# A change to a kernel

A Trainium2 kernel in Tile. Each change is traced through the code before it is run; then its result is given, and at the end why.

## The inputs

From the reference program:

~~~python
D_MODEL = 1024
BATCH = 1
SEQ = 1024
DEPTH = 1
CHUNK = 64
CONV_WIDTH = 512
CONV_GROUPS = 8
CONV_TAPS = 3
N_HEADS = 8
HEAD_DIM = 64
ATTN_WIDTH = N_HEADS * HEAD_DIM
D_FF = 4 * D_MODEL
Q_BLOCK = 128
N_MOD = 6
EPS = 1e-6
IN_COLS = 3 * CONV_WIDTH + 3 * ATTN_WIDTH + 2 * D_MODEL
kernel_name = "hybrid_shortconv_stickbreaking_block"
_drawn_inputs = setup_inputs
def setup_inputs(seed: int = 0) -> dict:
    key = jax.random.key(seed)
    ks = jax.random.split(key, 16)
    f32 = jnp.float32
    L, D = DEPTH, D_MODEL
    def nrm(k, shape, fan_in):
        return jax.random.normal(k, shape, f32) * (fan_in ** -0.5)
    def gain(k):
        return 1.0 + 0.05 * jax.random.normal(k, (L, D), f32)
    return {
        "x": jax.random.normal(ks[0], (BATCH, SEQ, D), f32),
        "c": jax.random.normal(ks[1], (BATCH, D), f32),
        "w_ada": nrm(ks[2], (L, D, N_MOD * D), D) * 0.5,
        "b_ada": 0.01 * jax.random.normal(ks[3], (L, N_MOD * D), f32),
        "g_pre_mix": gain(ks[4]),
        "g_post_mix": gain(ks[5]),
        "g_pre_mlp": gain(ks[6]),
        "g_post_mlp": gain(ks[7]),
        "w_in": nrm(ks[8], (L, D, IN_COLS), D),
        "conv_w": nrm(ks[9], (L, CONV_TAPS, CONV_WIDTH), CONV_TAPS),
        "w_proj_conv": nrm(ks[10], (L, CONV_WIDTH, D), CONV_WIDTH),
        "w_proj_attn": nrm(ks[11], (L, ATTN_WIDTH, D), ATTN_WIDTH),
        "w_out": nrm(ks[12], (L, D, D), D),
        "w_mlp_in": nrm(ks[13], (L, D, D_FF), D),
        "w_mlp_out": nrm(ks[14], (L, D_FF, D), D_FF),
    }
def setup_inputs(seed=0):
    import zlib
    import numpy as np
    out = dict(_drawn_inputs(seed))
    spreads = {}
    factors = {'b_ada': 3.55, 'g_post_mlp': 2.777}
    for name, (base, spread) in spreads.items():
        noise = np.random.default_rng([zlib.crc32(name.encode()), seed]).standard_normal(out[name].shape)
        drawn = base * np.exp(spread * noise) if base else spread * noise
        out[name] = __import__('jax').numpy.asarray(drawn.astype(out[name].dtype))
    for name, factor in factors.items():
        out[name] = (out[name] * factor).astype(out[name].dtype)
    return out
~~~

## The kernel

This version passes the check below. Parts that the changes do not touch are left out, as marked.

~~~python
from contextlib import ExitStack
import concourse.bass as bass
import concourse.tile as tile
from concourse import mybir
from concourse._compat import with_exitstack
from concourse.masks import make_identity
F32 = mybir.dt.float32
F32R = mybir.dt.float32r
BF16 = mybir.dt.bfloat16
AF = mybir.ActivationFunctionType
ALU = mybir.AluOpType
PSUM = bass.MemoryType.PSUM
DRAM = bass.MemoryType.DRAM
P = 128
D = 1024
T = 1024
NB = T // P
KC = D // P
CW = 512
NH = 8
HD = 64
DFF = 4096
EPS = 1e-6
HALF = 512
@with_exitstack
def block_kernel(
# ... lines 27 to 29 left out
    c: bass.AP,
    w_ada: bass.AP,
    b_ada: bass.AP,
    g_pre_mix: bass.AP,
    g_post_mix: bass.AP,
    g_pre_mlp: bass.AP,
    g_post_mlp: bass.AP,
    w_in: bass.AP,
    conv_w: bass.AP,
    w_proj_conv: bass.AP,
# ... lines 40 to 44 left out
):
    nc = tc.nc
    x, out = x[0], out[0]
    w_ada, w_in, conv_w = w_ada[0], w_in[0], conv_w[0]
    w_proj_conv, w_proj_attn, w_out = w_proj_conv[0], w_proj_attn[0], w_out[0]
    w_mlp_in, w_mlp_out = w_mlp_in[0], w_mlp_out[0]
    halves = (slice(0, HALF), slice(HALF, T))
    uid = [0]
    def nm(s):
        uid[0] += 1
        return f"{s}_{uid[0]}"
    def open_pool(es, name, **kw):
        kw = {"bufs": 1, "reuse_waits": "tile", **kw}
        return es.enter_context(tc.tile_pool(name=name, **kw))
    cst = ctx.enter_context(tc.tile_pool(name="cst", bufs=1))
    wp = ctx.enter_context(tc.tile_pool(name="wp", bufs=2))
    dram = ctx.enter_context(tc.tile_pool(name="dram", bufs=1, space=DRAM))
    y_d = dram.tile([4, P, T], F32, name="y_d")
    o_d = dram.tile([4, P, T], F32, name="o_d")
    sg_d = dram.tile([2 * KC, P, T], F32, name="sg_d")
    x1_d = dram.tile([T, D], F32, name="x1_d")
    f_d = dram.tile([DFF // P, P, T], F32, name="f_d")
    mod_d = dram.tile([4, D], F32, name="mod_d")
    def bank(pool, tag, bufs=None):
        return pool.tile([P, HALF], F32, tag=tag, name=nm(tag), bufs=bufs)
    def raw_tile(shape=(P, D), tag="raw"):
        return wp.tile(list(shape), F32, tag=tag, name=nm(tag), bufs=3 if tag == "raw" else 2)
    def f(ap):
        return ap.bitcast(F32)
    def sub(o, a, b, eng):
        eng.tensor_tensor(o, a, b, op=ALU.subtract)
    def add(o, a, b, eng):
        eng.tensor_tensor(o, a, b, op=ALU.add)
    def split(src, hi, lo, eng=nc.vector):
        nc.scalar.copy(hi, src)
        sub(lo, src, f(hi), eng)
    def load_cols(w, m):
        raw = raw_tile((P, KC, P))
        nc.sync.dma_start(raw, w[:, m * P : (m + 1) * P].rearrange("(a p) n -> p a n", p=P))
        hi = wp.tile([P, KC, P], F32R, tag="wh", name=nm("wh"), bufs=2)
        lo = wp.tile([P, KC, P], F32R, tag="wl", name=nm("wl"), bufs=2)
        split(raw, hi, lo)
        return hi, lo
    def mm3(ps, pairs):
        n = len(pairs)
        for i, ((lh, ll), (rh, rl)) in enumerate(pairs):
            nc.tensor.matmul(ps, lh, rh, start=i == 0, stop=False)
            nc.tensor.matmul(ps, lh, rl, start=False, stop=False)
            nc.tensor.matmul(ps, ll, rh, start=False, stop=i == n - 1)
    def rstd_of(parts):
        r = cst.tile([P, 1], F32, tag="rstd", name=nm("rstd"), bufs=4)
        v = cst.tile([P, 1], F32, tag="var", name=nm("var"), bufs=4)
        nc.vector.scalar_tensor_tensor(
            v, parts[:, 0:1], EPS, parts[:, 1:2], op0=ALU.add, op1=ALU.add
        )
        nc.gpsimd.tensor_tensor(r, v, mhalf, op=ALU.pow)
        return r
    def sums():
        return cst.tile([P, 2], F32, tag="ss", name=nm("ss"), bufs=6)
    def gemv(acc, j, new):
        nc.gpsimd.memset(acc, 0.0)
        nc.sync.dma_start(acc[0:1, :], b_ada[:, j * D : (j + 1) * D])
        for k in range(KC):
            raw = new(k)
            nc.sync.dma_start(raw, w_ada[k * P : (k + 1) * P, j * D : (j + 1) * D])
            nc.vector.scalar_tensor_tensor(
                acc, raw, c_col[:, k : k + 1], acc, op0=ALU.mult, op1=ALU.add
            )
            yield
    def columns(acc, dst, pool, tag):
        for q in range(2):
            ps = bank(pool, tag)
            for j in range(4):
                k = q * 4 + j
                nc.tensor.transpose(ps[:, j * P : (j + 1) * P], acc[:, k * P : (k + 1) * P], ident)
            nc.vector.tensor_reduce(
                dst[:, q * 4 : q * 4 + 4], ps.rearrange("p (a b) -> p a b", b=P),
                axis=mybir.AxisListType.X, op=ALU.add,
            )
    ORDER = (1, 2, 6, 5, 7, 3, 4)
    def side_s(x11, x12, x21, x22, new, eng):
        s1, s2, s3, s4 = (new() for _ in range(4))
        add(s1, x21, x22, eng)
        sub(s2, s1, x11, eng)
        sub(s3, x11, x21, eng)
        sub(s4, x12, s2, eng)
        return {1: x11, 2: x12, 3: s4, 4: x22, 5: s1, 6: s2, 7: s3}
    def side_t(y11, y12, y21, y22, new, eng):
        t1, t2, t3, t4 = (new() for _ in range(4))
        sub(t1, y12, y11, eng)
        sub(t2, y22, t1, eng)
        sub(t3, y22, y12, eng)
        sub(t4, y21, t2, eng)
        return {1: y11, 2: y21, 3: y22, 4: t4, 5: t1, 6: t2, 7: t3}
    def parts(src, new, eng):
        hi, lo = new(), new()
        split(src, hi, lo, eng)
        return hi, lo
    def build_t(quads, yop, i, k, eng=nc.vector):
        (q11, q12), (q21, q22) = quads[k]
        src = {1: q11, 2: q21, 3: q22, 4: q21, 5: q11, 6: q22, 7: q12}[i]
        if i == 6:
            sub(q11, q12, q11, eng)
            sub(q12, q22, q12, nc.gpsimd)
            sub(q22, q22, q11, eng)
        elif i == 4:
            sub(q21, q21, q22, nc.gpsimd)
        split(src, *yop[i][k])
    def pair_factors(raw, new_f, new_r):
        xs = {1: raw[0][:, :, :P], 2: raw[1][:, :, :P]}
        def split_of(i):
            if i not in xs:
                xs.update(side_s(
                    raw[0][:, :, :P], raw[1][:, :, :P], raw[0][:, :, P:], raw[1][:, :, P:],
                    new_f, nc.gpsimd,
                ))
            return parts(xs[i], lambda: new_r(i), nc.vector)
        return split_of
    def pair_products(pool, nk, xop, yop, keep, done):
        def product(i, ps, first):
            (xh, xl), yk = xop[i], yop[i]
            for k in range(nk):
                yh, yl = yk[k]
                for j, (l, r) in enumerate(
                    ((xh[:, k, :], yh), (xh[:, k, :], yl), (xl[:, k, :], yh))
                ):
                    nc.tensor.matmul(
                        ps, l, r, start=first and k == 0 and j == 0,
                        stop=k == nk - 1 and j == 2, skip_group_check=True,
                    )
        a, b = bank(pool, "s"), bank(pool, "s")
        product(1, a, True)
        c1 = keep(a, 0, 0)
        yield 1
        product(2, b, True)
        done(0, 0, b, c1)
        yield 2
        product(6, a, False)
        c2 = keep(a, 0, 1)
        yield 6
        cc = bank(pool, "s")
        product(5, cc, True)
        yield 5
        product(7, a, False)
        c3 = keep(a, 1, 1)
        done(1, 1, cc, c3)
        yield 7
        product(3, cc, False)
        done(0, 1, cc, c2)
        yield 3
        product(4, a, False)
        done(1, 0, a, None)
        yield 4
    def pipeline(n, factors, products, first=None, tail=None, early=None):
        split_of, xop, gens, late = {}, {p: {} for p in range(n)}, {}, []
        if first:
            done, split_of[0] = first
            xop[0].update(done)
        else:
            split_of[0] = factors(0)
        rest = [i for i in ORDER if i not in xop[0]]
        if not early:
            for i in rest:
                xop[0][i] = split_of[0](i)
# ... lines 209 to 213 left out
        for at, p in enumerate(order):
# ... lines 215 to 217 left out
            if early and at == 4:
                early()
            if p not in gens:
                gens[p] = products(p, xop[p])
            late.insert(len(late) if early and at == 3 else 0, (p, next(gens[p])))
            while late and not (early and at in (2, 3)):
                q, i = late.pop(0)
                if q + 1 < n:
                    if q + 1 not in split_of:
                        split_of[q + 1] = factors(q + 1)
                    xop[q + 1][i] = split_of[q + 1](i)
                elif tail:
                    tail(i)
        for g in gens.values():
            assert next(g, None) is None
    def out_pair():
        return [raw_tile((P, 2, HALF), t) for t in ("wh", "wl")]
    def flat(t):
        return t.rearrange("p a b -> p (a b)")
    def keeper(fo):
        def keep(ps, r, half):
            nc.scalar.copy(fo[r][:, half, :], ps)
            return fo[r][:, half, :]
        return keep
    def resident(m):
        where = {1: (0, 0), 2: (4, 0), 3: (4, 1), 5: (0, 1)}
        return {
            i: [tuple(t[:, k0 + k, halves[h]] for t in m) for k in range(4)]
            for i, (k0, h) in where.items()
        }
    def column_pair(w, c0):
        raws = []
        for kk in range(2):
            r = raw_tile((P, 4, 2 * P))
            nc.sync.dma_start(
                r, w[kk * HALF : (kk + 1) * HALF, c0 : c0 + 2 * P].rearrange("(a p) n -> p a n", p=P)
            )
            raws.append(r)
        return raws
    c_col = cst.tile([P, KC], F32, name="c_col")
    cw = cst.tile([P, 4, 3], F32, name="cw")
    a1 = cst.tile([P, KC], F32, name="a1")
    b1 = cst.tile([P, KC], F32, name="b1")
    a2 = cst.tile([P, KC], F32, name="a2")
    b2 = cst.tile([P, KC], F32, name="b2")
    gcol = cst.tile([P, 2, KC], F32, name="gcol")
    with nc.allow_non_contiguous_dma(reason="small vectors"):
        nc.sync.dma_start(c_col, c.rearrange("o (k p) -> p (o k)", p=P))
        nc.sync.dma_start(gcol[:, 0, :], g_pre_mix.rearrange("o (k p) -> p (o k)", p=P))
    ident = cst.tile([P, P], F32, name="ident")
    make_identity(nc, ident)
    ones = cst.tile([P, P], F32, name="ones")
    nc.gpsimd.memset(ones, 1.0)
    mhalf = cst.tile([P, 1], F32, name="mhalf")
    nc.gpsimd.memset(mhalf, -0.5)
    dmask = cst.tile([P, T], BF16, name="dmask")
    nc.gpsimd.memset(dmask[:, : T - P], 0.0)
    nc.gpsimd.memset(dmask[:, T - P :], 1.0)
    nc.gpsimd.affine_select(
        dmask[:, T - P :], dmask[:, T - P :], pattern=[[1, P]], compare_op=ALU.is_ge,
        fill=0.0, base=0, channel_multiplier=-1,
    )
    conv_es, big, attn = ExitStack(), ExitStack(), ExitStack()
    cv = open_pool(conv_es, "cv", side="right")
    hp = open_pool(big, "hp")
    hT = (hp.tile([P, KC, T], F32R, name="hTh"), hp.tile([P, KC, T], F32R, name="hTl"))
    vp = open_pool(attn, "vp")
    vs = vp.tile([P, NB, NH, 2, HD], F32R, name="vs")
    with ExitStack() as es:
        st = open_pool(es, "st")
        pst = open_pool(es, "pst", space=PSUM)
        v0 = 3 * CW + 2 * NH * HD
        SW = 2 * P
        xs, wv, vb, turned = {}, {}, {}, {}
        begun, opened = set(), []
        bcol = cst.tile([P, 2, KC], F32, name="bcol")
        with nc.allow_non_contiguous_dma(reason="small vectors"):
            nc.sync.dma_start(bcol, b_ada[:, : 2 * D].rearrange("o (j k p) -> p (o j) k", p=P, j=2))
        accs = [cv.tile([P, D], F32, tag=t, name=nm("acc"), bufs=1) for t in ("acc", "cy")]
        mod = bank(pst, "c", 1)
        def x_block(b):
            tag = ("wl", "wh", "wl", "wh", "cu", "row", "raw", "raw")[b]
            if 4 <= b < 6:
                xt = cv.tile([P, T + 2 * (b == 4)], F32, tag=tag, name=nm("xb"), bufs=1)[:, :D]
            else:
                xt = raw_tile(tag=tag)
            nc.sync.dma_start(xt, x[b * P : (b + 1) * P, :])
            ss = sums()
            for q in range(2):
                junk = st.tile([P, HALF], F32, tag="tmp", name=nm("junk"), bufs=4)
                nc.scalar.activation(
                    junk, xt[:, halves[q]], AF.Square, scale=D**-0.5, accum_out=ss[:, q : q + 1]
                )
            nc.vector.tensor_scalar(xt, xt, rstd_of(ss), None, op0=ALU.mult)
            xs[b] = xt
        def column(s, j, n):
            c0 = 4 * s + 2 * j + n
            return mod[:, c0 : c0 + 1]
        def slab(s, j, half):
            cols, on_pe = slice(s * SW, (s + 1) * SW), (s, j, half) in ON_PE
            raw = (
                st.tile([P, 4, SW], F32, tag="wa", name=nm("wa"), bufs=3) if half
                else raw_tile((P, 4, SW))
            )
            nc.sync.dma_start(
                raw,
                w_ada[halves[half], j * D + s * SW : j * D + (s + 1) * SW].rearrange(
                    "(a p) n -> p a n", p=P
                ),
            )
            for a in range(4):
                ck = c_col[:, half * 4 + a : half * 4 + a + 1]
                if on_pe:
                    for n in range(2):
                        accumulate(column(s, j, n), raw[:, a, n * P : (n + 1) * P], ck)
                elif (s, j) not in begun:
                    nc.vector.tensor_scalar(accs[j][:, cols], raw[:, a, :], ck, None, op0=ALU.mult)
                    begun.add((s, j))
                else:
                    nc.vector.scalar_tensor_tensor(
                        accs[j][:, cols], raw[:, a, :], ck, accs[j][:, cols], op0=ALU.mult, op1=ALU.add
                    )
        def accumulate(o, l, r):
            nc.tensor.matmul(o, l, r, start=not opened, stop=True, skip_group_check=True)
            opened.append(o)
        def gains(s):
            for j in range(2):
                for n in range(2):
                    k = 2 * s + n
                    if (s, j) in begun:
                        accumulate(column(s, j, n), accs[j][:, k * P : (k + 1) * P], ones[:, 0:1])
            ks = slice(2 * s, 2 * s + 2)
            add(a1[:, ks], mod[:, 4 * s + 2 : 4 * s + 4], bcol[:, 1, ks], nc.vector)
            add(b1[:, ks], mod[:, 4 * s : 4 * s + 2], bcol[:, 0, ks], nc.vector)
            nc.vector.scalar_tensor_tensor(
                a1[:, ks], a1[:, ks], 1.0, gcol[:, 0, ks], op0=ALU.add, op1=ALU.mult
            )
        def value_rows(s):
            raw = raw_tile((P, 2, CW))
            nc.sync.dma_start(
                raw, w_in[s * SW : (s + 1) * SW, v0 : v0 + CW].rearrange("(a p) n -> p a n", p=P)
            )
            for n in range(2):
                hi, lo = wv[2 * s + n] = tuple(
                    st.tile([P, CW], F32R, name=f"wv{w}{2 * s + n}") for w in "hl"
                )
                split(raw[:, n, :], hi, lo, nc.gpsimd)
        def turn(k, blocks):
            pt = turned[k, blocks] = bank(pst, "tr", 2)
            for i, b in enumerate(blocks):
                nc.tensor.transpose(pt[:, i * P : (i + 1) * P], xs[b][:, k * P : (k + 1) * P], ident)
        def shift(k, blocks):
            n, pt = len(blocks) * P, turned.pop((k, blocks))
            t = st.tile([P, HALF], F32, tag="tmp", name=nm("tmp"), bufs=4)
            nc.scalar.activation(
                t[:, :n], pt[:, :n], AF.Identity, scale=a1[:, k : k + 1], bias=b1[:, k : k + 1]
            )
            to = slice(blocks[0] * P, blocks[0] * P + n)
            split(t[:, :n], hT[0][:, k, to], hT[1][:, k, to])
        def values(k, blocks):
            for b in blocks:
                if not k:
                    vb[b] = bank(pst, "v", 5)
                s = slice(b * P, (b + 1) * P)
                (lh, ll), (rh, rl) = (hT[0][:, k, s], hT[1][:, k, s]), wv[k]
                for i, (l, r) in enumerate(((lh, rh), (lh, rl), (ll, rh))):
                    nc.tensor.matmul(
                        vb[b], l, r, start=k == 0 and i == 0, stop=k == KC - 1 and i == 2,
                        skip_group_check=True,
                    )
                if k == KC - 1:
                    split(
                        vb[b].rearrange("p (h d) -> p h d", d=HD),
                        vs[:, b, :, 0, :], vs[:, b, :, 1, :],
                    )
        ON_PE = {(0, 0, 0), (0, 0, 1)}
        groups = {"A": (0, 1, 2, 3), "B": (4,), "C": (5, 6, 7), "a": (0, 1), "d": (2, 3), "b": (4,), "c": (5, 6, 7)}
        steps = {"x": x_block, "s": slab, "g": gains, "w": value_rows}
        def run(order):
            for step in order.split():
                what, n = step.rstrip("0123456789"), [int(d) for d in step if d.isdigit()]
                if what in steps:
                    steps[what](*n)
                else:
                    {"t": turn, "h": shift, "v": values}[what[0]](*n, groups[what[1]])
        order = """
            x0 x1 s000 x2 x3 tA0 tA1 s001 s010 s011 g0 w0 hA0 hA1 va0 vd0 x4 s100 s101 s110 s111 w1 tB0 tB1 hB0 hB1 va1 g1 vd1 tA2 tA3 hA2 hA3 vb0 vb1
            va2 vd2 tB2 tB3 hB2 hB3 va3 s200 s201 s210 s211 g2 w2 vd3 tA4 tA5 hA4 hA5 vb2 vb3
            va4 vd4 tB4 tB5 hB4 hB5 va5 s300 s301 s310 s311 g3 w3 vd5 tA6 tA7 hA6 hA7 vb4 vb5
            x5 x6 x7 va6 vd6 tB6 tB7 hB6 hB7 va7 vd7 tC0 tC1 hC0 hC1 vb6 vb7
            vc0 tC2 hC2 vc1 tC3 hC3 vc2 tC4 hC4 vc3 tC5 hC5 vc4 tC6 hC6 vc5 tC7 hC7 vc6 vc7
        """
        with tc.manual_schedule(engines={mybir.EngineType.PE, mybir.EngineType.SP}):
            run(order)
    psm_es = ExitStack()
    psm = open_pool(psm_es, "psm", bufs=3, space=PSUM)
    with nc.allow_non_contiguous_dma(reason="small vectors"):
        for k in range(4):
            nc.sync.dma_start(
                cw[:, k, :], conv_w[:, k * P : (k + 1) * P].rearrange("t p -> p t")
            )
        nc.sync.dma_start(gcol[:, 1, :], g_pre_mlp.rearrange("o (k p) -> p (o k)", p=P))
    def project(ps, w, half):
        s = halves[half]
        for k in range(KC):
            for i, (a, b) in enumerate(((0, 0), (0, 1), (1, 0))):
                nc.tensor.matmul(
                    ps, w[a][:, k, :], hT[b][:, k, s], start=k == 0 and i == 0,
                    stop=k == KC - 1 and i == 2, skip_group_check=True,
                )
            yield k
    with ExitStack() as es:
        at = open_pool(es, "at")
        pat = open_pool(es, "pat", space=PSUM)
        q0, k0 = 3 * CW, 3 * CW + NH * HD
        r = [slice(0, HD), slice(HD, P)]
        qkl = {}
        def queries(p):
            qs = [at.tile([P, T], F32R, tag="qs", name=nm("qs"), bufs=3) for _ in range(2)]
            qkl[p] = [qs]
            def use(half, ps):
                s = halves[half]
                for e in range(2):
                    nc.scalar.activation(qs[e][r[e], s], ps[r[e]], AF.Copy, scale=HD**-0.5)
                    nc.vector.scalar_tensor_tensor(
                        qs[e][r[1 - e], s], ps[r[e]], HD**-0.5, f(qs[e][r[e], s]),
                        op0=ALU.mult, op1=ALU.subtract,
                    )
            return use
        def keys(p):
            ks = [at.tile([P, T], F32R, tag="ks", name=nm("ks"), bufs=3) for _ in range(2)]
            kl = at.tile([P, T], F32R, tag="kl", name=nm("kl"), bufs=2)
            qkl[p] += [ks, kl]
            def use(half, ps):
                s = halves[half]
                for e in range(2):
                    nc.scalar.copy(ks[e][r[e], s], ps[r[e]])
                    nc.scalar.copy(ks[e][r[1 - e], s], ps[r[e]])
                    nc.vector.tensor_tensor(
                        kl[r[e], s], ps[r[e]], f(ks[e][r[e], s]), op=ALU.subtract
                    )
            return use
        uy = {}
        def conv_gate(k):
            uy[k] = y = cv.tile([P, T], F32, tag="cy", name=nm("cy"), bufs=1)
            return lambda half, ps: nc.scalar.copy(y[:, halves[half]], ps)
        def conv_taps(k):
            u = cv.tile([P, T + 2], F32, tag="cu", name=nm("cu"), bufs=1)
            y = uy[k]
            nc.gpsimd.memset(u[:, 0:2], 0.0)
            def use(half, ps):
                s = halves[half]
                nc.vector.tensor_tensor(
                    u[:, s.start + 2 : s.stop + 2], ps, y[:, s], op=ALU.mult
                )
                nc.vector.tensor_scalar(
                    y[:, s], u[:, s.start : s.stop], cw[:, k, 0:1], None, op0=ALU.mult
                )
                for j in (1, 2):
                    nc.vector.scalar_tensor_tensor(
                        y[:, s], u[:, s.start + j : s.stop + j], cw[:, k, j : j + 1], y[:, s],
                        op0=ALU.mult, op1=ALU.add,
                    )
            return use
        def conv_out(k):
            y = uy[k]
            def use(half, ps):
                s = halves[half]
                nc.vector.tensor_tensor(y[:, s], ps, y[:, s], op=ALU.mult)
                nc.sync.dma_start(y_d[k, :, s], y[:, s])
            return use
        def projections(seq):
            ahead = load_cols(w_in, seq[0][1])
            for n, (begin, m, j) in enumerate(seq):
                w = ahead
                if n + 1 < len(seq):
                    ahead = load_cols(w_in, seq[n + 1][1])
                use = begin(j)
                for half in range(2):
                    ps = bank(psm, "mm")
                    for k in project(ps, w, half):
                        if k == KC - 1:
                            use(half, ps)
                        yield
        conv = [
            (fn, m0 + k, k) for k in range(4)
            for fn, m0 in ((conv_gate, CW // P), (conv_taps, 2 * CW // P), (conv_out, 0))
        ]
        qk = [(fn, m0 // P + p, p) for p in range(4) for fn, m0 in ((queries, q0), (keys, k0))]
        CONV = ((2, 0, 0), (1, 0, 0), (1, 0, 1), (1, 2, 1))
        seq, rest = qk[0:2], list(conv)
        for p, (n0, n1, n2) in enumerate(CONV):
            seq += rest[:n0] + qk[2 * p + 2 : 2 * p + 4] + rest[n0 : n0 + n1 + n2]
            rest = rest[n0 + n1 + n2 :]
        fill = projections(seq + rest)
        def weights_of(hd, i, out):
            p, e = hd // 2, hd % 2
            qs, ks, kl = qkl[p]
            rows = slice(e * HD, (e + 1) * HD)
            w = (i + 1) * P
            t = slice(i * P, (i + 1) * P)
            pt = at.tile([P, T + 1], F32, tag="pt", name=nm("pt"), bufs=2)
            if i % 2:
                a = cv.tile([P, T], F32, tag=("acc", "row")[i // 2 % 2], name=nm("a"), bufs=1)
            else:
                a = at.tile([P, T], F32, tag="a", name=nm("a"), bufs=2)
            out.append(a)
            nc.gpsimd.memset(pt[:, w : w + 1], 1.0)
            for s0 in range(0, w, HALF):
                s1 = min(w, s0 + HALF)
                m1 = max(s1, s0 + 2 * P)
                z = bank(pat, "z", 2)
                nc.tensor.matmul(
                    z[:, : m1 - s0], qs[e][:, t], ks[e][:, s0:m1], start=True, stop=False
                )
                nc.tensor.matmul(
                    z[:, : m1 - s0], qs[e][rows, t], kl[rows, s0:m1], start=False, stop=True
                )
                nc.scalar.activation(pt[:, s0:s1], z[:, : s1 - s0], AF.Sigmoid, scale=-1.0)
                nc.scalar.activation(a[:, s0:s1], z[:, : s1 - s0], AF.Sigmoid)
                if s1 == w:
                    nc.gpsimd.affine_select(
                        a[:, i * P : w], a[:, i * P : w], pattern=[[-1, P]],
                        compare_op=ALU.is_gt, fill=0.0, base=0, channel_multiplier=1,
                    )
                    nc.vector.tensor_tensor_scan(
                        pt[:, 0:w][:, ::-1], pt[:, 0:w][:, ::-1], dmask[:, T - w : T][:, ::-1],
                        1.0, ALU.mult, ALU.max,
                    )
                    nc.vector.tensor_tensor(a[:, 0:w], a[:, 0:w], pt[:, 1 : w + 1], op=ALU.mult)
                yield
        def weights(hd, g, aa):
            for i in (2 * g, 2 * g + 1):
                yield from weights_of(hd, i, aa)
        def attend(hd, g, aa):
            p, e = hd // 2, hd % 2
            own, other = slice(e * HD, (e + 1) * HD), slice((1 - e) * HD, (2 - e) * HD)
            parts, po = {}, None
            def turn(jp):
                diag = jp == g
                pa = bank(pat, "tr", 2)
                th, tl = parts[jp] = turned[seen[0] % 2]
                seen[0] += 1
                pa3 = pa.rearrange("p (a b) -> p a b", b=P)
                for j in range(2):
                    for t in range(2):
                        if diag and j > t:
                            continue
                        s = (2 * jp + j) * P
                        nc.tensor.transpose(pa3[:, 2 * j + t, :], aa[t][:, s : s + P], ident)
                for b in ((slice(0, 2), slice(3, 4)) if diag else (slice(0, 4),)):
                    to = slice(b.start + 1, b.stop + 1)
                    split(pa3[:, b, :], th[:, to, :], tl[:, to, :])
            def weigh(jp):
                nonlocal po
                po = po if jp else bank(pat, "o", 1)
                for j in range(2):
                    v = vs[:, 2 * jp + j, hd, :, :]
                    for n, part in enumerate(parts[jp]):
                        nc.tensor.matmul(
                            po[:, : 2 * P], v,
                            part[:, 0:5:4, :] if j and jp == g else part[:, 2 * j + 1 : 2 * j + 3, :],
                            start=jp == 0 and j == 0 and n == 0,
                            stop=jp == g and j == 1 and n == 1,
                        )
            def finish():
                ot = at.tile([P, 2 * P], F32, tag="ot", name=nm("ot"), bufs=1)
                nc.scalar.copy(ot[own], po[other, : 2 * P])
                nc.vector.tensor_tensor(ot[own], po[own, : 2 * P], ot[own], op=ALU.add)
                nc.sync.dma_start(o_d[p, own, 2 * g * P : (2 * g + 2) * P], ot[own])
            for jp in range(g + 1):
# ... lines 589 to 595 left out
        PACE = (1, 1, 1, 1)
        def window(u):
            now = attend(*units[u], aa[u])
            aa[u + 1] = []
            nxt = weights(*units[u + 1], aa[u + 1]) if u + 1 < len(units) else iter(())
            going = [nxt, now]
            while going:
                for it in list(going):
                    if next(it, "end") == "end":
                        going.remove(it)
                    else:
                        yield
        turned = [[at.tile([P, 5, P], F32R, name=nm("tu")) for _ in "hl"] for _ in range(2)]
# ... lines 609 to 614 left out
        with tc.manual_schedule(engines={mybir.EngineType.PE}):
            for _ in range(5 * KC):
                next(fill)
            for _ in weights(0, 0, aa[0]):
                pass
            for p, (n0, n1, n2) in enumerate(CONV):
                mid = n1 + 2 * (p < 3)
                for us, n in ((range(0, 3), n0), (range(3, 7), mid), (range(7, 8), n2)):
                    steps = sum(
                        PACE[u % 4] * (2 * (u % 4) + 2 + (2, 4, 4, 2)[u % 4] * (8 * p + u + 1 < len(units)))
                        for u in us
                    )
                    credit = 0.0
                    for u in us:
                        for _ in window(8 * p + u):
                            credit += PACE[u % 4] * KC * (2 * n - (not (p or us[0]))) / steps
                            while credit >= 1.0 - 1e-6:
                                credit -= 1.0
                                next(fill)
            due.pop()()
    attn.close()
    ga0 = 3 * CW + 3 * NH * HD
    psg_es = ExitStack()
    with ExitStack() as es:
# ... lines 639 to 641 left out
        for i in (4, 6, 7):
            t = [gy.tile([P, 4, HALF], F32R, name=f"gy{i}{w}") for w in "hl"]
            yop[i] = [tuple(u[:, k, :] for u in t) for k in range(4)]
        quads = []
        for k in range(4):
            e = {}
            for q, i in ((11, 1), (12, 5), (22, 3), (21, 2)):
                e[q] = gt.tile([P, HALF], F32, tag="e", name=nm("e"), bufs=8)
                hi, lo = yop[i][k]
                add(e[q], f(hi), f(lo), nc.gpsimd if q in (11, 21) else nc.vector)
            quads.append([[e[11], e[12]], [e[21], e[22]]])
            for i in (6, 7, 4):
# ... lines 654 to 660 left out
        def gate_factors(p):
            split_of = pair_factors(
                column_pair(w_in, ga0 + 2 * p * P),
                lambda: gt.tile([P, 4, P], F32, tag="s", name=nm("s"), bufs=4),
                lambda i: gt.tile([P, 4, P], F32R, tag="e", name=nm("t"), bufs=8)
                if p >= 2 and i in (7, 3, 4)
                else gt.tile([P, 4, P], F32R, tag="t", name=nm("t"), bufs=12),
            )
            def with_modulation(i):
                parts = split_of(i)
                if p >= 2:
                    next(mods, None)
                return parts
            return with_modulation
        def gate_products(p, xop):
            fo = out_pair()
            def done(r, half, ps, kept):
                o = fo[r][:, half, :]
                if kept is not None:
                    nc.vector.tensor_tensor(o, ps, kept, op=ALU.add)
                nc.scalar.activation(o, ps if kept is None else o, AF.Sigmoid)
                if (r, half) in ((0, 1), (1, 0)):
                    nc.sync.dma_start(sg_d[2 * p + r], flat(fo[r]))
            if p == KC - 1:
                for _ in mods:
                    pass
                load_y()
            return pair_products(psg, 4, xop, yop, keeper(fo), done)
        def modulation():
            ends = []
            def end(i, acc):
                if i in (1, 2):
                    columns(acc, b2 if i == 1 else a2, psg, "s")
                    return
                row = cv.tile([1, D], F32, tag="row", name=nm("row"), bufs=1)
                for q in range(2):
                    ps = bank(psg, "s")
                    nc.tensor.matmul(ps, ones, acc[:, halves[q]], start=True, stop=True)
                    nc.scalar.copy(row[:, halves[q]], ps[0:1, :])
                nc.sync.dma_start(mod_d[i : i + 1, :], row)
            for i in range(4):
                acc = cv.tile([P, D], F32, tag="acc", name=nm("acc"), bufs=1)
                for k in gemv(acc, 2 + i, lambda k: cv.tile(
                    [P, T + 2 * (k % 2)], F32, tag=("cy", "cu")[k % 2], name=nm("wa"), bufs=1
                )[:, :D]):
                    yield
                yield
                end(i, acc)
        mods = modulation()
        yq = []
        def load_y():
            for k, tag in zip(range(4), ("cu", "cy", "acc", "row")):
                t = cv.tile([P, T], F32, tag=tag, name=nm("yr"), bufs=1)
                nc.sync.dma_start(t, y_d[k])
                yq.append(t)
        pipeline(KC, gate_factors, gate_products)
    big.close()
    nc.vector.scalar_tensor_tensor(a2, a2, 1.0, gcol[:, 1, :], op0=ALU.add, op1=ALU.mult)
    gp_es, br_es, cy_es = ExitStack(), ExitStack(), ExitStack()
    gp = open_pool(gp_es, "gp", bufs=16)
    ow = open_pool(br_es, "ow")
    cyp = open_pool(cy_es, "cyp", side="right")
    def gslot(dtype=F32, shape=(P, HALF)):
        return gp.tile(list(shape), dtype, tag="g", name=nm("g"))
    def branch_operand(pool, raw):
        parts_of = []
        for k in range(4):
            hi, lo = (pool.tile([P, T], F32R, name=nm("br")) for _ in "hl")
            split(raw[k], hi, lo)
            parts_of.append([(hi[:, h], lo[:, h]) for h in halves])
        return parts_of
    def branch_weight(w, p):
        raw = raw_tile((P, 4, 2 * P))
        nc.sync.dma_start(
            raw, w[:, 2 * p * P : (2 * p + 2) * P].rearrange("(a p) n -> p a n", p=P)
        )
        hi, lo = raw_tile((P, 4, 2 * P), "wh"), raw_tile((P, 4, 2 * P), "wl")
        hi, lo = hi.bitcast(F32R), lo.bitcast(F32R)
        split(raw, hi, lo)
        return hi, lo
    def branch(w, operand, m0, use):
        ahead = branch_weight(w, 0)
        for p in range(KC // 2):
            hi, lo = ahead
            if p + 1 < KC // 2:
                ahead = branch_weight(w, p + 1)
            for m in (2 * p, 2 * p + 1):
                sg = ow.tile([P, T], F32, tag="sg", name=nm("sg"), bufs=4)
                nc.sync.dma_start(sg, sg_d[m0 + m])
                s = slice((m % 2) * P, (m % 2 + 1) * P)
                for half in range(2):
                    ps = bank(psg, "s")
                    mm3(ps, [((hi[:, k, s], lo[:, k, s]), operand[k][half]) for k in range(4)])
                    use(m, half, ps, sg[:, halves[half]])
    yop = branch_operand(cyp, yq)
    oq = []
    for k, tag in zip(range(4), ("cu", "cy", "acc", "row")):
        t = cv.tile([P, T], F32, tag=tag, name=nm("or"), bufs=1)
        nc.sync.dma_start(t, o_d[k])
        oq.append(t)
    g1 = {}
    def gated(m, half, ps, sg):
        t = g1[m, half] = gslot()
        nc.vector.tensor_tensor(t, ps, sg, op=ALU.mult)
    branch(w_proj_conv, yop, 0, gated)
    oop = branch_operand(ow, oq)
# ... lines 767 to 770 left out
    mT = (mp.tile([P, KC, T], F32R, name="mTh"), mp.tile([P, KC, T], F32R, name="mTl"))
    rows = {}
    def row_parts(k, new):
        raw = raw_tile()
        nc.sync.dma_start(raw, w_out[k * P : (k + 1) * P, :])
        rows[k] = [(new(), new()) for _ in range(2)]
        for q in range(2):
            nc.scalar.copy(rows[k][q][0], raw[:, halves[q]])
        for q in range(2):
            hi, lo = rows[k][q]
            sub(lo, raw[:, halves[q]], f(hi), nc.vector)
    def merged(m, half, ps, sg):
        o, t = ow.tile([P, HALF], F32, tag="o", name=nm("o"), bufs=4), g1[m, half]
        nc.vector.tensor_tensor(o, ps, sg, op=ALU.mult)
        add(t, t, o, nc.gpsimd)
        late.append((m, half))
        if len(late) > 1:
            merge()
    def merge():
        m, half = late.pop(0)
        split(g1[m, half], mT[0][:, m, halves[half]], mT[1][:, m, halves[half]])
        if half and m >= 5:
            row_parts(m - 5, lambda: gslot(F32R))
# ... lines 794 to 799 left out
    def hslot(dtype=F32, shape=(P, HALF)):
        return tk.tile(list(shape), dtype, tag="h", name=nm("h"), bufs=16)
    def yslot(dtype=F32R, shape=(P, HALF)):
        return tk.tile(list(shape), dtype, tag="y", name=nm("y"), bufs=24)
    mlp_first = {}
    def mlp_factors(p):
        raw = column_pair(w_mlp_in, 2 * p * P)
        def new(i):
            ahead = i in (1, 2)
            at = gslot if p == 1 and ahead or p % 2 == 0 else hslot
            at = yslot if p == 0 and ahead else at
            return at(F32R, (P, 4, P))
        return pair_factors(raw, lambda: gslot(F32, (P, 4, P)), new)
# ... lines 813 to 829 left out
            t = raw_tile(tag="wh")
# ... lines 831 to 879 left out
    NP = DFF // (2 * P)
    GROUPS = (2, 4, 4, 4, 2)
    NG = len(GROUPS)
    HERE = {
# ... lines 884 to 886 left out
    WHERE = {
# ... lines 888 to 890 left out
    SUMS = {
# ... lines 892 to 899 left out
    def raw_of(role, j, side):
        if (role, j, side) not in raw_at:
            if role == "X":
                for q in range(2):
                    t = raw_tile((P, 2, HALF), "wh" if side == "x" else "wl")
                    for r in range(2):
                        raw_at["X", 2 * q + r, side] = t[:, r, :]
            else:
                raw_at[role, j, side] = gslot() if j < 2 else hslot()
        return raw_at[role, j, side]
    def load(g, role, sides="xy"):
        p0 = sum(GROUPS[:g])
        for j in range(GROUPS[g]):
            for side in sides:
                a, n = HERE[side][role]
                m = 2 * (p0 + j) + a
                src = f_d[m] if side == "y" else w_mlp_out[m * P : (m + 1) * P, :]
                nc.sync.dma_start(raw_of(role, j, side), src[:, halves[n]])
# ... lines 918 to 949 left out
        at = n % 2, j, side
        if at not in made_at:
# ... lines 952 to 955 left out
        def rest_of_h():
            norm_columns(prev, NB - 1)
            for i in (6, 7, 4):
                yop[i] = [(yslot(), yslot()) for _ in range(4)]
            for i in (3, 6, 5, 7, 4):
                for k in range(4):
                    build_t(quads, yop, i, k)
        def mlp_products(p, xop):
            fo = out_pair()
            def done(r, half, ps, kept):
                o = fo[r][:, half, :]
                if kept is None:
                    nc.scalar.copy(o, ps)
                else:
                    nc.vector.tensor_tensor(o, ps, kept, op=ALU.add)
                nc.vector.scalar_tensor_tensor(o, o, 0.0, o, op0=ALU.max, op1=ALU.mult)
                if (r, half) in ((0, 1), (1, 0)):
                    nc.sync.dma_start(f_d[2 * p + r], flat(fo[r]))
            return pair_products(psg, 4, xop, yop, keeper(fo), done)
        def mlp_tail(i):
            if i == 1:
                for role in "ADBC":
                    load(0, role)
            elif i == 5:
                make(0)
            elif i == 3:
                make(1)
# ... lines 983 to 987 left out
    with ExitStack() as es:
        ml = open_pool(es, "ml", side="right")
        fr = open_pool(es, "fr", bufs=16, side="right")
        acc = ml.tile([P, NB, D], F32, name="ffacc")
        def frslot():
            return fr.tile([P, HALF], F32R, tag="fr", name=nm("fr"))
        STEPS = (
# ... lines 995 to 998 left out
        def product(ps, fs, b, start):
            s = slice(b * P, (b + 1) * P)
            for j, ((xh, xl), (yh, yl)) in enumerate(fs):
                for n, (l, r) in enumerate(((yh, xh), (yh, xl), (yl, xh))):
                    nc.tensor.matmul(
                        ps, l[:, s], r, start=start and j == 0 and n == 0,
                        stop=j == len(fs) - 1 and n == 2, skip_group_check=True,
                    )
        def gather(ps, b, half, n, fresh):
            o = acc[:, half * 4 + b, halves[n]]
            if fresh:
                nc.scalar.copy(o, ps)
            else:
                nc.vector.tensor_tensor(o, ps, o, op=ALU.add)
# ... lines 1013 to 1035 left out
        def finish_half(b, q, eng):
            n, s = halves[q], slice(b * P, (b + 1) * P)
            if b not in blocks:
                xt = [fr.tile([P, HALF], F32, tag="fr", name=nm("xt")) for _ in "01"]
# ... lines 1040 to 1057 left out
        WHOLE = {2: (0, 0), 7: (1, 1), 3: (1, 0), 4: (0, 1)}
# ... lines 1059 to 1071 left out
_INS = ["x", "c", "w_ada", "b_ada", "g_pre_mix", "g_post_mix", "g_pre_mlp", "g_post_mlp",
        "w_in", "conv_w", "w_proj_conv", "w_proj_attn", "w_out", "w_mlp_in", "w_mlp_out"]
_OUTS = [((1, 1024, 1024), "float32")]
def kernel(**inputs):
# ... lines 1076 to 1082 left out
    for name in _INS:
        a = _np.ascontiguousarray(inputs[name])
        arrays[f"in_{name}_dram"] = a
        args.append(nc.dram_tensor(f"in_{name}_dram", a.shape, _mybir.dt.from_np(a.dtype), kind="ExternalInput").ap())
    for i, (shape, dtype) in enumerate(_OUTS):
        dt = _mybir.dt.from_np(_np.dtype(dtype))
        args.append(nc.dram_tensor(f"out_{i}_dram", shape, dt, kind="ExternalOutput").ap())
# ... lines 1090 to 1095 left out
~~~

## The check

Each version is built for the chip and then run in the instruction-level simulator with its race detector on. The run must end, and the outputs must be finite and agree with the reference within bounds. A version can fail by a data race, a semaphore race, a deadlock, NaN or inf, wrong values, a read of memory that it has not written, or a refusal by the build. The simulator fills memory that was never written with NaN and refuses most reads of bytes that still belong to an earlier tile. Tile gives a tile its slot at its first write; tiles of one tag take their slots in the order in which the code first writes them, while other ready work may be reordered; a deadlock over slots is found when the kernel is built. The race detector takes semaphore waits and drains, with what follows from them, as order. Queue order serves between TensorE's matmuls and transposes, except in the row-tile case below; on another engine it does not order a compute instruction's write after an earlier compute instruction's read, whatever the distance. It also counts as data races, when nothing orders them, two engines on one PSUM bank and 32-partition quadrant, reads included; two matmuls from different row tiles of one tiling mode into one bank and quadrant; and two Pool instructions in which different Q7 cores both read or both write the same 16 partitions, the cores being counted from each operand's start partition. A wait on an engine's compute instruction covers its earlier compute instructions. Most reads of SBUF or PSUM bytes last written under another tensor's name are refused, padding included.

## Change 1, to the kernel above

~~~diff
--- before.py
+++ after.py
@@ -287,9 +287,8 @@
         st = open_pool(es, "st")
         pst = open_pool(es, "pst", space=PSUM)
         v0 = 3 * CW + 2 * NH * HD
-        SW = 2 * P
         xs, wv, vb, turned = {}, {}, {}, {}
-        begun, opened = set(), []
+        opened, staged = [], [0]
         bcol = cst.tile([P, 2, KC], F32, name="bcol")
         with nc.allow_non_contiguous_dma(reason="small vectors"):
             nc.sync.dma_start(bcol, b_ada[:, : 2 * D].rearrange("o (j k p) -> p (o j) k", p=P, j=2))
@@ -308,60 +307,63 @@
                 nc.scalar.activation(
                     junk, xt[:, halves[q]], AF.Square, scale=D**-0.5, accum_out=ss[:, q : q + 1]
                 )
-            nc.vector.tensor_scalar(xt, xt, rstd_of(ss), None, op0=ALU.mult)
+            nc.scalar.activation(xt, xt, AF.Copy, scale=rstd_of(ss))
             xs[b] = xt
-        def column(s, j, n):
-            c0 = 4 * s + 2 * j + n
-            return mod[:, c0 : c0 + 1]
-        def slab(s, j, half):
-            cols, on_pe = slice(s * SW, (s + 1) * SW), (s, j, half) in ON_PE
-            raw = (
-                st.tile([P, 4, SW], F32, tag="wa", name=nm("wa"), bufs=3) if half
-                else raw_tile((P, 4, SW))
-            )
-            nc.sync.dma_start(
-                raw,
-                w_ada[halves[half], j * D + s * SW : j * D + (s + 1) * SW].rearrange(
-                    "(a p) n -> p a n", p=P
-                ),
-            )
-            for a in range(4):
-                ck = c_col[:, half * 4 + a : half * 4 + a + 1]
-                if on_pe:
-                    for n in range(2):
-                        accumulate(column(s, j, n), raw[:, a, n * P : (n + 1) * P], ck)
-                elif (s, j) not in begun:
-                    nc.vector.tensor_scalar(accs[j][:, cols], raw[:, a, :], ck, None, op0=ALU.mult)
-                    begun.add((s, j))
-                else:
-                    nc.vector.scalar_tensor_tensor(
-                        accs[j][:, cols], raw[:, a, :], ck, accs[j][:, cols], op0=ALU.mult, op1=ALU.add
-                    )
+        def stage(shape):
+            staged[0] += 1
+            if staged[0] % 2:
+                return raw_tile(shape)
+            return st.tile(list(shape), F32, tag="wa", name=nm("wa"), bufs=3)
+        def column(k, j):
+            return mod[:, 2 * k + j : 2 * k + j + 1]
         def accumulate(o, l, r):
             nc.tensor.matmul(o, l, r, start=not opened, stop=True, skip_group_check=True)
             opened.append(o)
-        def gains(s):
+        def slab(k, n, j):
+            cols, rows, acc = slice(k * P, (k + n) * P), KC // n, accs[j]
+            on_pe, begun = ON_PE.get((k, j), ()), False
+            for q in range(n):
+                raw = stage((P, rows, n * P))
+                nc.sync.dma_start(
+                    raw,
+                    w_ada[q * rows * P : (q + 1) * rows * P, j * D + cols.start : j * D + cols.stop]
+                    .rearrange("(a p) n -> p a n", p=P),
+                )
+                for a in range(rows):
+                    m = q * rows + a
+                    cm = c_col[:, m : m + 1]
+                    if m in on_pe:
+                        for i in range(n):
+                            accumulate(column(k + i, j), raw[:, a, i * P : (i + 1) * P], cm)
+                    elif not begun:
+                        nc.vector.tensor_scalar(acc[:, cols], raw[:, a, :], cm, None, op0=ALU.mult)
+                        begun = True
+                    else:
+                        nc.vector.scalar_tensor_tensor(
+                            acc[:, cols], raw[:, a, :], cm, acc[:, cols], op0=ALU.mult, op1=ALU.add
+                        )
+        def gains(k, n):
             for j in range(2):
-                for n in range(2):
-                    k = 2 * s + n
-                    if (s, j) in begun:
-                        accumulate(column(s, j, n), accs[j][:, k * P : (k + 1) * P], ones[:, 0:1])
-            ks = slice(2 * s, 2 * s + 2)
-            add(a1[:, ks], mod[:, 4 * s + 2 : 4 * s + 4], bcol[:, 1, ks], nc.vector)
-            add(b1[:, ks], mod[:, 4 * s : 4 * s + 2], bcol[:, 0, ks], nc.vector)
+                for m in range(k, k + n):
+                    if len(ON_PE.get((k, j), ())) < KC:
+                        accumulate(column(m, j), accs[j][:, m * P : (m + 1) * P], ones[:, 0:1])
+            ks = slice(k, k + n)
+            m3 = mod[:, 2 * k : 2 * (k + n)].rearrange("p (k j) -> p j k", j=2)
+            add(a1[:, ks], m3[:, 1], bcol[:, 1, ks], nc.vector)
+            add(b1[:, ks], m3[:, 0], bcol[:, 0, ks], nc.vector)
             nc.vector.scalar_tensor_tensor(
                 a1[:, ks], a1[:, ks], 1.0, gcol[:, 0, ks], op0=ALU.add, op1=ALU.mult
             )
-        def value_rows(s):
-            raw = raw_tile((P, 2, CW))
+        def value_rows(k, n):
+            raw = stage((P, n, CW))
             nc.sync.dma_start(
-                raw, w_in[s * SW : (s + 1) * SW, v0 : v0 + CW].rearrange("(a p) n -> p a n", p=P)
+                raw, w_in[k * P : (k + n) * P, v0 : v0 + CW].rearrange("(a p) n -> p a n", p=P)
             )
-            for n in range(2):
-                hi, lo = wv[2 * s + n] = tuple(
-                    st.tile([P, CW], F32R, name=f"wv{w}{2 * s + n}") for w in "hl"
+            for i in range(n):
+                hi, lo = wv[k + i] = tuple(
+                    st.tile([P, CW], F32R, name=f"wv{w}{k + i}") for w in "hl"
                 )
-                split(raw[:, n, :], hi, lo, nc.gpsimd)
+                split(raw[:, i, :], hi, lo, nc.gpsimd)
         def turn(k, blocks):
             pt = turned[k, blocks] = bank(pst, "tr", 2)
             for i, b in enumerate(blocks):
@@ -390,7 +392,7 @@
                         vb[b].rearrange("p (h d) -> p h d", d=HD),
                         vs[:, b, :, 0, :], vs[:, b, :, 1, :],
                     )
-        ON_PE = {(0, 0, 0), (0, 0, 1)}
+        ON_PE = {(0, 0): range(8)}
         groups = {"A": (0, 1, 2, 3), "B": (4,), "C": (5, 6, 7), "a": (0, 1), "d": (2, 3), "b": (4,), "c": (5, 6, 7)}
         steps = {"x": x_block, "s": slab, "g": gains, "w": value_rows}
         def run(order):
@@ -401,9 +403,10 @@
                 else:
                     {"t": turn, "h": shift, "v": values}[what[0]](*n, groups[what[1]])
         order = """
-            x0 x1 s000 x2 x3 tA0 tA1 s001 s010 s011 g0 w0 hA0 hA1 va0 vd0 x4 s100 s101 s110 s111 w1 tB0 tB1 hB0 hB1 va1 g1 vd1 tA2 tA3 hA2 hA3 vb0 vb1
-            va2 vd2 tB2 tB3 hB2 hB3 va3 s200 s201 s210 s211 g2 w2 vd3 tA4 tA5 hA4 hA5 vb2 vb3
-            va4 vd4 tB4 tB5 hB4 hB5 va5 s300 s301 s310 s311 g3 w3 vd5 tA6 tA7 hA6 hA7 vb4 vb5
+            x0 x1 x2 x3 s010 s011 w01 tA0 tA1 g01 hA0 va0 s110 s111 w11 vd0 g11 hA1 va1
+            s220 s221 w22 tA2 tA3 vd1 x4 tB0 tB1 hB0 hB1 vb0 g22 hA2 hA3 vb1
+            va2 vd2 tB2 tB3 hB2 hB3 va3 s420 s421 g42 w42 vd3 tA4 tA5 hA4 hA5 vb2 vb3
+            va4 vd4 tB4 tB5 hB4 hB5 va5 s620 s621 g62 w62 vd5 tA6 tA7 hA6 hA7 vb4 vb5
             x5 x6 x7 va6 vd6 tB6 tB7 hB6 hB7 va7 vd7 tC0 tC1 hC0 hC1 vb6 vb7
             vc0 tC2 hC2 vc1 tC3 hC3 vc2 tC4 hC4 vc3 tC5 hC5 vc4 tC6 hC6 vc5 tC7 hC7 vc6 vc7
         """
~~~

### Trace

1. The hunks, in order.
 - Hunk 1 drops `SW`. `begun` is no longer shared, and `opened, staged = [], [0]` is new.
 - Hunk 2a turns the normalisation in `x_block` from a VectorE `tensor_scalar` into `nc.scalar.activation(xt, xt, AF.Copy, scale=rstd_of(ss))`.
 - Hunk 2b adds `stage`, which alternates tag "raw" (3 slots) with tag "wa" (3 slots). `column` becomes column 2k+j of `mod`, in the PSUM tag "c".
 - Hunk 2c makes `slab` take (k, n, j), with n DMAs of 8/n row blocks by n*128 columns. `gains` and `value_rows` take (k, n).
 - Hunk 3 sets `ON_PE = {(0, 0): range(8)}`.
 - Hunk 4 rewrites `order`, which moves the "tr" and "v" bank tiles, the "wa" and "raw" loads, and all PE and SP program order.

2. Normalisation. The operand `rstd_of(ss)` is a [P,1] F32 SBUF tile written by `nc.gpsimd.tensor_tensor(r, v, mhalf, op=ALU.pow)`. The Trainium skill's ScalarE page allows scale as a [128,1] per-partition pointer operand, and in and out are the same full extent. Its first reader follows its writer across engines, so Tile supplies a wait. Bias stays at the default; nothing printed shows a refusal of Copy with a pointer scale, though a builder rule on it is not visible.

3. `stage`, first trips. Call 1 is s010 with shape (P, 8, 128), tag raw, 8*128*4 = 4096 bytes. Call 2 is s011, wa. Call 3 is w01 with (P, 1, 512), raw, 2048 bytes. Calls 4 and 5 are s110 (wa) and s111 (raw), and call 6 is w11 (wa). For s220, n=2 gives rows=4 and calls 7 and 8, each (P, 4, 256) = 4096 bytes. No tile exceeds the old 4096 bytes of either tag, so space does not grow.

4. Slab indices. For s620, k=6 and n=2: `cols` is 768:1024, q=1 covers rows 512:1024, and the columns are j*D+768 to j*D+1024. With n=1, q=0 covers rows 0:1024. `m` runs 0..7 in every case and `c_col[:, m:m+1]` matches the row block. The values are the same matrix-vector product as before. `begun` is local, and the first non-PE block writes `acc[:, cols]` before it is read. Slab (0,1,0) never writes `accs[0][:, 0:128]`; is that read? `if len(ON_PE.get((k, j), ())) < KC` gives 8 < 8, false, so it is skipped. `tA0` reads `xs`, not `accs`. That closes.

5. The `mod` bank. The first accumulate is in s010 with start=True and clears the bank's bits on all four quadrants. All later ones have start=False, so the first write to each column overwrites and later ones add. Sixteen columns, 2k+j for k=0..7, do not overlap. `mod[:, 2k:2(k+n)].rearrange("p (k j) -> p j k", j=2)` puts j=1 in `m3[:, 1]`, which adds to `bcol[:, 1, ks]`; a1 is the scale. This agrees with the old mapping.

6. "v" banks: va0 takes two, vd0 two, vb0 one, five in all, and `bufs` is 5. They are released by k=7 splits after vb7. Then vc0 takes three. va7 and vd7 precede it, so this is fine. PSUM holds c 1 + tr 2 + v 5 = 8 banks, so no ninth exists.

7. "tr" banks: `pt = turned[k, blocks] = bank(pst, "tr", 2)`. Each tile is written by `turn` (PE transposes) and last read by `shift` (the ScalarE `AF.Identity`). Running the order:
 - tA0 takes slot 0 and tA1 takes slot 1.
 - hA0 frees slot 0 and hA1 frees slot 1, both before tA2 in the text. hA0 needs g01 and hA1 needs g11, whose PE matmuls come before tA2.
 - tA2 takes slot 0 and tA3 takes slot 1.
 - vd1 and x4 touch no "tr" tile.
 - tB0 is the third live "tr" tile: hA2 and hA3 stand later, after `g22`. tB1 is the fourth.
 In the old order, each pair of turns was followed by its own two shifts before the next turn, as in `tB0 tB1 hB0 hB1 va1 g1 vd1 tA2 tA3 hA2 hA3`.

8. Can hA2 run early and free slot 0 before tB0? hA2 is a ScalarE instruction, not under the manual schedule, so it may be moved ahead of later text if ready. Its operands are `scale=a1[:, k : k + 1], bias=b1[:, k : k + 1]` with k=2. The writes to a1[:, 2:4] and b1[:, 2:4] are in `gains(2, 2)`, which reads `mod[:, 4:8]`.

9. What fills mod[:, 4:8]? `ON_PE.get((2, j), ())` is empty, so in s220 and s221 no matmul is issued and the products go to `accs`. The four matmuls are issued in gains(2, 2), `accumulate(column(m, j), accs[j][:, m * P : (m + 1) * P], ones[:, 0:1])`, on PE. The block is inside `tc.manual_schedule(engines={mybir.EngineType.PE, mybir.EngineType.SP})`, so PE follows the text: tA2, tA3, vd1, tB0, tB1, vb0, g22.

10. The cycle follows. tB0's first transpose needs a "tr" slot. Slot 0 is released only after hA2 and slot 1 only after hA3. Both need a1 and b1 from g22's adds, which need g22's matmuls on PE, and those are behind tB0 on PE. Nothing lets PE pass tB0, and no third "tr" slot exists. ScalarE, VectorE or Pool reordering cannot break the cycle, as the edge from g22's matmul to tB0 is PE program order.

11. Could the first group do the same? tA0 and tA1 take both slots before g01, and only g01, va0, s110's side work, vd0 and g11 stand on PE before tA2. None writes a "tr" tile, so that stretch closes.

12. Later stretches: tB2 tB3 hB2 hB3, tA4 tA5 hA4 hA5, tB4 tB5, tA6 tA7, tB6 tB7, tC0 tC1 hC0 hC1 pair up, and tC2 hC2 singly. There g42 and g62 stand before their turns. Only the tA2..hA3 stretch holds four turns with no shift.

13. Weighing. The slab arithmetic, `mod` columns and slot sizes close. The remaining fault is certain on every schedule: tB0 waits for a "tr" slot that only hA2 or hA3 can release, and those wait for PE work placed after tB0. The slot deadlock is met when the kernel is built, before any numbers exist. The only rival is an unseen builder refusal of the Copy activation with a pointer scale, which nothing printed supports. The forecast is a deadlock.

Verdict before the run: it deadlocks (chance of passing: 2 in 100).

### Result

The version deadlocked.

~~~text
DeadlockException: Deadlock detected!
Tile cu_184_1131 (needed by I-1132, InstMemset from kernel.py::470) is waiting for a slot of tag 'cu' of pool 'cv' (bufs=1); all of that tag's slots are held by xb_49_315.
Tile tr_55_327 (needed by I-328, InstMatmult from kernel.py::370) is waiting for a slot of tag 'tr' of pool 'pst' (bufs=2); all of that tag's slots are held by tr_47_299, tr_48_304.
Tile raw_136_829 (needed by I-830, InstDMACopy from kernel.py::83) is waiting for a slot of tag 'raw' of pool 'wp' (bufs=3); all of that tag's slots are held by raw_100_587, raw_133_823, raw_94_575.
Tile wh_134_825 (needed by I-827, InstTensorCopy from kernel.py::79) is waiting for a slot of tag 'wh' of pool 'wp' (bufs=2); all of that tag's slots are held by wh_10_128, wh_22_152.
If the tiles on a line above must be live at the same time, raise bufs= for their tag or give some of them another tag.
  line 1093, in kernel: with _tile.TileContext(nc, schedule_with_timeline_sim=True) as tc:
~~~

## Trying a fix

Steps 7 to 10 found it: `tr_55_327`, needed by I-328, is `tB0`'s bank, and holders `tr_47_299` and `tr_48_304` are those of `tA2` and `tA3`. The `cu`, `raw` and `wh` lines follow. The repair puts `g22 hA2 hA3` before `tB0`.

~~~diff
--- before.py
+++ after.py
@@ -405,5 +405,5 @@
         order = """
             x0 x1 x2 x3 s010 s011 w01 tA0 tA1 g01 hA0 va0 s110 s111 w11 vd0 g11 hA1 va1
-            s220 s221 w22 tA2 tA3 vd1 x4 tB0 tB1 hB0 hB1 vb0 g22 hA2 hA3 vb1
+            s220 s221 w22 tA2 tA3 vd1 x4 g22 hA2 hA3 tB0 tB1 hB0 hB1 vb0 vb1
             va2 vd2 tB2 tB3 hB2 hB3 va3 s420 s421 g42 w42 vd3 tA4 tA5 hA4 hA5 vb2 vb3
             va4 vd4 tB4 tB5 hB4 hB5 va5 s620 s621 g62 w62 vd5 tA6 tA7 hA6 hA7 vb4 vb5
~~~

The matmuls of `g22` now precede `tB0` on PE, so `hA2` and `hA3` can free both "tr" slots. The loads keep their order on SP, `vb0` still takes the fifth "v" bank, and no tile grows. Every `h` step follows its `g` step. The remaining risk is a later fault that the deadlock hid, such as in the Copy activation with a pointer scale; its in-place operands and waits look sound. Chance of passing: 90 in 100.

The patched version passed the check.

The run confirms that the moved steps close the deadlock and that no second fault lay behind it for the check; the patched version was not run on a chip. The patch cures the fault and keeps the rest of the change. It gives up the chance for PE to do `tB0`, `tB1` and `vb0` while `g22` still waits for its products. More "tr" banks are no other cure, since all eight are taken.

## Why change 1 failed

The deciding rule comes from the code: `tc.manual_schedule` keeps PE in text order, and a bank of the tag "tr" comes back only after its last reader, here a `shift`. Any `gains` whose matmuls feed the shifts of two live turns must therefore stand on PE before a third turn. Before the change, each pair of turns had its two shifts and their `gains` ahead of the next turn, and that kept two banks enough.

On a chip. The build stops while the instructions are being ordered, so no program exists and nothing reaches a chip.

The trace in hindsight. Steps 7 to 10 decided it, and they hold.

Step 11 is false in "only g01, va0, s110's side work, vd0 and g11 stand on PE before tA2". Between tA1 and tA2 the PE work is g01, va0, vd0, g11 and va1; s110 issues no matmul, since `ON_PE` holds only (0, 0). Its conclusion holds, as va1 writes no "tr" tile either.

Step 6 is false in "They are released by k=7 splits after vb7" for four of the five "v" banks: the splits of va7 and vd7 release those, and both steps stand before vb7. Only the bank of block 4 waits for vb7. Its conclusion holds, since `vc0` needs three banks and comes later.

The doubt in step 2, whether the builder takes the Copy activation with a pointer scale, is settled: the patched version keeps that line and passed. It also keeps the lines for the slab, `mod` and `stage` that steps 3 to 5 checked, and its outputs agreed with the reference.

To carry over. When a hand-written order on a fixed PE queue is changed, count the live tiles of each PSUM tag turn by turn, and check that, for at least one of the live tiles, any PE work its last read depends on stands before the turn that needs a slot.
